# Modulated transformer block: gated feed-forward layers and a bidirectional chunked linear recurrence

A Trainium2 kernel in Tile, and a series of changes to it. Each change is traced through the code, then its result is given.

The kernel runs a gated feed-forward layer, a time-mix block and a pooling branch over 1152 tokens in three blocks of 384, with the weight projections built from three float32r products of split halves. The recurrence runs 36 steps of `main`, each handling one 64-token chunk per direction; the generator `solve(i)` inverts the chunk matrices for steps 4i to 4i+3 and leaves them in `Wb[i % 2]`. Between the matmul groups of a step, `between` advances the solves, the group norms and a `filler` that computes gate and pool projections from streamed weight pairs `wh`/`wl`. Tile derives all semaphores and slot waits from the program order of the accesses. `manual_schedule` fixes the order of the engines it names, the Tensor engine alone in the recurrence of this kernel, while ready work on the others may be reordered.

## The kernel

This version passes the check below. Parts that the changes do not touch are left out, as marked.

~~~python
import math
from contextlib import ExitStack
import concourse.bass as bass
import concourse.tile as tile
from concourse import mybir
from concourse._compat import with_exitstack
F32 = mybir.dt.float32
F32R = mybir.dt.float32r
AF = mybir.ActivationFunctionType
ALU = mybir.AluOpType
AX = mybir.AxisListType
PSUM = bass.MemoryType.PSUM
DRAM = bass.MemoryType.DRAM
P = 128
TAIL = 4
MODS = 3
EARLY = 8
AHEAD = 60
SPREAD = (6, 9, 10)
PWGAP = 4
GAP = 3
HOLD = (lambda l, q: l[0], lambda l, q: q[0], lambda l, q: q[1])
LAG = 3
GAPR = 2
PER = 1
TENG = "pv"
EW = 128 + 1040
D = 1024
KT = 8
T = 1152
TC = 128
BN = 384
PADW = 1300
NB = 3
CH = 64
NCHUNK = T // CH
NFF = 22
H = 16
NP = 8
NSHIFT = 27
ALPHA = 2.0 ** 0.25
LN_EPS = 1e-5
GN_EPS = 64e-5
CDEC = math.exp(-0.5)
SEGS = {0: ((0, 128, 0), (128, 384, 1)), 1: ((0, 384, 1),), 2: ((0, 384, 1),)}
WINDOWS = (2, 4, 8, 16)
PO = {}
# ... lines 48 to 52 left out
NPAR = _o
@with_exitstack
def tile_step(ctx: ExitStack, tc: tile.TileContext, I: dict, O: dict):
    nc = tc.nc
    V, A, G, S, PE = nc.vector, nc.scalar, nc.gpsimd, nc.sync, nc.tensor
    cpool = ctx.enter_context(tc.tile_pool(name="cpool", bufs=1))
    dram = ctx.enter_context(tc.tile_pool(name="scr", bufs=1, space=DRAM))
    par = cpool.tile([P, NPAR], F32, name="par")
    S.dma_start(par, I["par"])
    cst = cpool.tile([P, 3, P], F32, name="cst")
    S.dma_start(cst, I["cst"])
    ident, ones, bd = cst[:, 0, :], cst[:, 1, :], cst[:, 2, :]
    eps_ln = cpool.tile([P, 1], F32, name="eps_ln")
    G.memset(eps_ln, LN_EPS)
    half = cpool.tile([P, 8], F32, name="half")
    G.memset(half, -0.5)
    lna = cpool.tile([P, 2, 16], F32, name="lna")
    for i, nm in enumerate(("ln_g", "ln_b")):
        V.tensor_scalar(lna[:, i, :], par[:, PO[nm]:PO[nm] + 16], ALPHA, None, ALU.mult)
    lnh = cpool.tile([P, 2, 2, 8, 2], F32, name="lnh")
    mod = cpool.tile([P, 72, 2], F32, name="mod")
    hb0 = cpool.tile([P, 32], F32, name="hb0")
    V.tensor_scalar(hb0, par[:, PO["w0"]:PO["w0"] + 32], 0.5, None, ALU.mult)
    oka = cpool.tile([P, 8], F32, name="oka")
    V.tensor_scalar(oka, par[:, PO["k_a"]:PO["k_a"] + 8], -1.0, 1.0, ALU.mult, ALU.add)
    def pcol(name, i):
        return par[:, PO[name] + i:PO[name] + i + 1]
    def mcol(i, kt, seg):
        return mod[:, i * 8 + kt, seg:seg + 1]
    x1_d = [dram.tile([P, KT, BN], F32, name=f"x1_{b}") for b in range(NB)]
    ak_d = [[dram.tile([6, P, NP, 256], F32, name=f"ak_{d}_{b}") for b in range(NB)] for d in range(2)]
    vt_d = [dram.tile([BN, D], F32, name=f"vt_{b}") for b in range(NB)]
    bon_d = [[dram.tile([P, 4, BN], F32, name=f"bon_{h}_{b}") for b in range(NB)] for h in range(2)]
    gab_d = [[dram.tile([P, 2, BN], F32, name=f"gab_{n}_{b}") for b in range(NB)] for n in range(8)]
    y_d = [[[dram.tile([P, 512], F32, name=f"y_{d}_{hb}_{t}") for t in range(9)] for hb in range(2)] for d in range(2)]
    yn_d = [[dram.tile([P, 4, BN], F32, name=f"yn_{hb}_{b}") for b in range(NB)] for hb in range(2)]
    qd_d = [[[dram.tile([2, 4, 6, 2, 32, 32], F32, name=f"qd_{d}_{hb}_{b}") for b in range(NB)] for hb in range(2)] for d in range(2)]
    nd_d = [[[dram.tile([32, 4, 6, 2, 32], F32, name=f"nd_{d}_{hb}_{b}") for b in range(NB)] for hb in range(2)] for d in range(2)]
    h2_d = [[dram.tile([P, KT, BN], F32, name=f"h2_{b}_{i}") for i in range(2)] for b in range(NB)]
    u_d = [dram.tile([P, T], F32, name=f"u_{g}") for g in range(4)]
    pin_d = [dram.tile([P, T], F32, name=f"pin_{g}") for g in range(4)]
    dn_d = [dram.tile([P, T], F32, name=f"dn_{i}") for i in range(4)]
    gd_d = dram.tile([P, T], F32, name="gd_d")
    class Weights:
        def __init__(self, pool, units, look=1, raw=2, hl=3, eng="pv", more=None):
            self.more = more
            self.pool, self.units, self.look, self.raw, self.hl, self.eng = pool, units, look, raw, hl, eng
            self.got = []
        def get(self, i, look=None):
            look = self.look if look is None else look
            while len(self.got) < min(len(self.units), i + 1 + look):
                j = len(self.got)
                src, w = self.units[j]
                r = self.pool.tile([P, D], F32, name="wr", tag="wr", bufs=self.raw)
                pl = self.more if self.more is not None and j % 4 > 1 else self.pool
                S.dma_start(r[:, :w], src)
                h = pl.tile([P, D], F32R, name="wh", tag="wh", bufs=self.hl)
                l = pl.tile([P, D], F32R, name="wl", tag="wl", bufs=self.hl)
                A.copy(h[:, :w], r[:, :w])
                e = G if self.eng[j % len(self.eng)] == "p" else V
                e.tensor_tensor(l[:, :w], r[:, :w], h[:, :w].bitcast(F32), ALU.subtract)
                self.got.append((h, l))
            return self.got[i]
    def mm3(ps, pairs, first=True, last=True):
        n = len(pairs)
        for k, (wh, wl, xh, xl) in enumerate(pairs):
            PE.matmul(ps, wh, xh, start=first and k == 0, stop=False)
            PE.matmul(ps, wh, xl, start=False, stop=False)
            PE.matmul(ps, wl, xh, start=False, stop=last and k == n - 1)
    def w3(w, kt):
        return w[:, kt * P:(kt + 1) * P]
    def split(t, hb, lb, kt, eng):
        A.copy(hb[:, kt, :], t)
        eng.tensor_tensor(lb[:, kt, :], t, hb[:, kt, :].bitcast(F32), ALU.subtract)
    class Norm:
        def __init__(self, b, acc, li, pl, psum, nt, hs=None, dst=None, per=1, last=False):
            self.b, self.acc, self.li, self.pl, self.psum, self.nt, self.hs, self.dst, self.per, self.last = b, acc, li, pl, psum, nt, hs, dst, per, last
        def t(self, nm):
            return self.pl.tile([P, BN], F32, name=nm, tag="t", bufs=self.nt)
        def add(self, n):
            acc = self.acc
            if n == 1:
                self.sum = self.t("lns")
                G.tensor_tensor(self.sum, acc[:, 0, :], acc[:, 1, :], ALU.add)
            elif n == 3:
                self.odd = self.t("lns")
                V.tensor_tensor(self.odd, acc[:, 2, :], acc[:, 3, :], ALU.add)
            elif n in (4, 6):
                G.tensor_tensor(self.sum, self.sum, acc[:, n, :], ALU.add)
            elif n in (5, 7):
                V.tensor_tensor(self.odd, self.odd, acc[:, n, :], ALU.add)
            if n == 7:
                V.tensor_tensor(self.sum, self.sum, self.odd, ALU.add)
        def run(self):
            b, acc, li = self.b, self.acc, self.li
            yield
            mp = self.psum.tile([P, 512], F32, name="lnm", tag="aux")
# ... lines 150 to 167 left out
            vp = self.psum.tile([P, 512], F32, name="lnv", tag="aux")
            for i in range(3):
                PE.matmul(vp[:, i:i + 1], sq[0][:, i * P:(i + 1) * P], ones[:, 0:1], start=True, stop=True, skip_group_check=True)
            vr = cpool.tile([P, 3], F32, name="lnvr", tag="lnvr", bufs=2)
# ... lines 172 to 178 left out
            rp = self.psum.tile([P, 512], F32, name="lnr", tag="aux")
# ... lines 180 to 220 left out
    def tick():
        for e in list(pending):
            if next(e[1], "end") == "end":
                pending.remove(e)
    def need(b):
        while any(e[0] == b for e in pending):
            tick()
    def start(nm):
        pending.append((nm.b, nm.run()))
        next(pending[-1][1])
    def ffn(which, hs, accs, W, pl, tpl, psum, gate_i, norm, nt, hook=None, order_b=(0, 1, 2), lead=None, h1=None):
        gs = {}
        def gtiles(j, bs):
            t = [pl.tile([P, EW], F32R, name=nm, tag=nm, bufs=3) for nm in ("gh", "gl")]
            for b in bs:
                gs[j, b] = t
        def gate(j, b, pg, pu):
            sg = tpl.tile([P, BN], F32, name="sg", tag="t", bufs=nt)
            A.activation(sg, pg[:, :BN], AF.Silu)
            lastv[0] = V.tensor_tensor(sg, sg, pu[:, :BN], ALU.mult)
            sl = slice(b * BN, (b + 1) * BN)
            A.copy(gs[j, b][0][:, sl], sg)
            G.tensor_tensor(gs[j, b][1][:, sl], sg, gs[j, b][0][:, sl].bitcast(F32), ALU.subtract)
        def gu(j, a, c, b):
            if hs is not h1:
                need(b)
            pp = [psum.tile([P, 512], F32, name="pg", tag="mm") for _ in range(2)]
            for w, ps in zip((a, c), pp):
                gemm(ps, w, hs, b)
                tick()
            gate(j, b, *pp)
        def out(js, ws, b, nm=None):
            sl = slice(b * BN, (b + 1) * BN)
            for n in range(8):
                po = psum.tile([P, 512], F32, name="po", tag="mm")
                mm3(po[:, :BN], [(w3(w[0], n), w3(w[1], n), gs[j, b][0][:, sl], gs[j, b][1][:, sl]) for j, w in zip(js, ws)])
                for s0, s1, g in SEGS[b]:
                    lastv[0] = V.scalar_tensor_tensor(accs[b][:, n, s0:s1], po[:, s0:s1], modh[:, gate_i // 4, n, g:g + 1],
                                           accs[b][:, n, s0:s1], ALU.mult, ALU.add)
                if nm is not None:
                    nm.add(n)
                if n % 4 == 3:
                    tick()
        M = NFF - TAIL
# ... lines 265 to 334 left out
    mod1 = cpool.tile([P, 8, 2], F32, name="mod1")
    modh = cpool.tile([P, 3, 8, 2], F32, name="modh")
    def modulation(silc, wms, i):
        part = cpool.tile([P, 8, 2, 2], F32, name="mpart", tag="mpart", bufs=2)
# ... lines 339 to 359 left out
    def pool(name, bufs=1, side="left", psum=False):
        kw = dict(space=PSUM) if psum else dict(side=side)
        return tc.tile_pool(name=name, bufs=bufs, reuse_waits="tile", **kw)
    def gemm(ps, w, hs, b, nk=KT, off=0):
        mm3(ps[:, :BN], [(w3(w[0], off + k), w3(w[1], off + k), hs[b][0][:, k, :], hs[b][1][:, k, :]) for k in range(nk)])
    class Shift:
        def __init__(self, pads, spl, psum):
            self.pads, self.spl, self.psum, self.n = pads, spl, psum, 0
        def begin(self, w):
            pad = self.pads[self.n % len(self.pads)]
            self.n += 1
            return w, pad, pad[:, 195:195 + 1040].rearrange("p (r c) -> p r c", c=65)
        def proj(self, it, b, hs):
            w, pad, grid = it
            ps = self.psum.tile([P, 512], F32, name="pm", tag="mm")
            gemm(ps, w, hs, b)
            if b == 0:
                A.copy(pad[:, 1:129], ps[:, 0:128])
                A.copy(grid[:, 0:4, 0:64], ps[:, 128:384].rearrange("p (r c) -> p r c", c=64))
            else:
                r0 = 4 + (b - 1) * 6
                A.copy(grid[:, r0:r0 + 6, 0:64], ps[:, :BN].rearrange("p (r c) -> p r c", c=64))
        def load(self, it, tag, bufs):
            w, pad, grid = it
            sh = self.spl.tile([P, EW], F32R, name="sh", tag=tag, bufs=bufs).bitcast(F32)
            S.dma_start(sh[0::2, 0:128], pad[0::2, 0:128])
            S.dma_start(sh[1::2, 0:128], pad[1::2, 2:130])
            for j, o in enumerate((-1, 1, -65, 65)):
                S.dma_start(sh[j::4, 128:], pad[j::4, 195 + o:195 + o + 1040])
            return sh
        def end(self, it, c, out, sh):
            w, pad, grid = it
            mu = pcol("mu", c)
            s3 = sh[:, 128:].rearrange("p (r c) -> p r c", c=65)[:, :, 0:64]
            o3 = out[:, TC:].rearrange("p (r c) -> p r c", c=64)
            G.tensor_tensor(sh[:, 0:128], sh[:, 0:128], pad[:, 1:129], ALU.subtract)
            G.tensor_tensor(s3, s3, grid[:, :, 0:64], ALU.subtract)
            V.scalar_tensor_tensor(out[:, 0:TC], sh[:, 0:128], mu, pad[:, 1:129], ALU.mult, ALU.add)
            V.scalar_tensor_tensor(o3, s3, mu, grid[:, :, 0:64], ALU.mult, ALU.add)
    PCst = cpool.tile([P, 2, NCHUNK, NP], F32, name="PCst")
# ... lines 400 to 404 left out
    def hblocks(nm):
        return [[(hpB if b else hpA).tile([P, KT, BN], F32R, name=f"{nm}{k}{b}", tag="hb") for k in "hl"] for b in range(NB)]
    with pool("facc") as facc, pool("f1w", side="right") as wmore, pool("f1p", 6, psum=True) as psum, pool("f1a", 2, psum=True) as paux:
        accs = [facc.tile([P, KT, BN], F32, name=f"acc{b}") for b in range(NB)]
        hs = hblocks("h1")
        W = Weights(wpool, [(I["ffn_in"][0, 0, i], D) for i in range(2)], look=2, raw=2, hl=2, eng="vpv", more=wmore)
        fm = slab.tile([P, 3 * PADW], F32, name="fm", tag="slab")
        silc = fm[:, 0:2 * D].rearrange("p (s d) -> p s d", s=2)
        wms = [fm[:, 2 * D + i * 512:2 * D + i * 512 + 512] for i in range(3)]
        with pool("st") as sp:
            cc = sp.tile([P, KT, 2], F32, name="cc")
            S.dma_start(cc, I["ccT"])
            A.activation(cc, cc, AF.Silu)
            m01 = sp.tile([P, 8, 2, 2], F32, name="m01")
            lead = [[psum.tile([P, 512], F32, name="pg", tag="mm") for _ in range(2)] for b in range(NB)]
            def mods01(kt):
                w1 = sp.tile([P, KT, P], F32, name="w1", tag="w1", bufs=6)
# ... lines 422 to 426 left out
                w0 = sp.tile([P, D], F32, name="w0", tag="w1", bufs=6)
# ... lines 428 to 431 left out
                pm = paux.tile([P, 2], F32, name="pmod", tag="aux")
                for k in range(KT):
                    PE.matmul(pm, w1[:, k, :], cc[:, k, :], start=(k == 0), stop=(k == KT - 1), skip_group_check=True)
                for s in range(2):
                    jk = sp.tile([P, D], F32, name="jk", tag="jk", bufs=1)
# ... lines 437 to 439 left out
                for b in range(NB):
                    t = sp.tile([P, BN], F32, name="hf", tag="hf", bufs=4)
# ... lines 442 to 457 left out
        with pool("f1") as fp:
            hs2 = hblocks("h2")
            def mods():
                for i in range(2, 9):
                    yield from modulation(silc, wms, i)
            mg = mods()
            def hook():
                with tc.issue_after(lastv[0].ins):
                    for _ in range(MODS):
                        next(mg, None)
            mix = I["w_mix"]
            for _ in ffn(0, hs, accs, W, fp, fp, psum, 2, lambda b: Norm(b, accs[b], 0, fp, paux, 6, hs2[b], x1_d[b], 4 if b == 2 else PER), 6, hook, lead=lead, h1=hs):
                hs = hs2
                slot = slab.tile([P, 3 * PADW], F32, name="pads", tag="slab")
# ... lines 472 to 478 left out
                def pin0(b):
                    ps = psum.tile([P, 512], F32, name="pm", tag="mm")
                    gemm(ps, W.get(d0 + 3), hs, b)
                    tick()
                    t = fp.tile([P, BN], F32, name="pin", tag="t", bufs=6)
                    A.copy(t, ps[:, :BN])
                    S.dma_start(pin_d[0][:, b * BN:(b + 1) * BN], t)
# ... lines 486 to 500 left out
                for u, nm in ((2, "g"), (0, "w"), (1, "a")):
                    t = fp.tile([P, EW], F32R, name=f"d{nm}", tag="gh", bufs=3).bitcast(F32)
# ... lines 503 to 509 left out
                    else:
                        th = fp.tile([P, EW], F32R, name="th", tag="gh", bufs=3)[:, 0:T]
                        tl = fp.tile([P, EW], F32R, name="tl", tag="gl", bufs=3)[:, 0:T]
# ... lines 513 to 518 left out
    with pool("mp", 4, psum=True) as psum, pool("ma", 2, psum=True) as paux, \
# ... lines 520 to 524 left out
        W = Weights(wpool, units, look=1, raw=2, hl=2)
        with pool("m1") as pl:
            shift = Shift(pads[:2], pl, psum)
            rkv0 = [pl.tile([P, T], F32, name="rkv", tag="rkv", bufs=4)]
# ... lines 529 to 533 left out
            for i, nm in enumerate(("w", "a")):
                dn[nm] = [mpool.tile([P, T], F32R, name=f"{nm}d{d}") for d in range(2)]
                for d in range(2):
                    S.dma_start(dn[nm][d].bitcast(F32), dn_d[2 * i + d])
            for p in range(NP):
                rkv = []
                for i in range(3):
                    t = rkv0.pop() if rkv0 else pl.tile([P, T], F32, name="rkv", tag="rkv", bufs=4)
# ... lines 542 to 550 left out
                lwh = pl.tile([P, 4, P], F32R, name="lwh", tag="lwh", bufs=1)
                lwl = pl.tile([P, 4, P], F32R, name="lwl", tag="lwl", bufs=1)
                V.tensor_copy(lwh, lw)
                V.tensor_tensor(lwl, lw, lwh.bitcast(F32), ALU.subtract)
                kkf = pl.tile([P, T], F32, name="kkf", tag="kkf", bufs=1)
                A.activation(kkf, rkv[1], AF.Copy, scale=pcol("k_k", p))
                sq = pl.tile([P, T], F32, name="sq", tag="sq", bufs=1)
                A.activation(sq, kkf, AF.Square)
                for b in range(NB):
                    sl = slice(b * BN, (b + 1) * BN)
                    ps = paux.tile([P, 512], F32, name="pn", tag="aux")
# ... lines 562 to 564 left out
                for b in range(NB):
# ... lines 566 to 568 left out
                    def tmp(nm, bufs=1, w=BN):
                        return pl.tile([P, w], F32, name=nm, tag=nm, bufs=bufs)
# ... lines 571 to 575 left out
                    ps = paux.tile([P, 512], F32, name="pb", tag="aux")
# ... lines 577 to 579 left out
                    ps = paux.tile([P, 512], F32, name="pv", tag="aux")
# ... lines 581 to 585 left out
                    pq = [psQ.tile([P, 6, 64], F32, name="pq", tag="q") for e in range(2)]
                    th = {}
                    for i, nm in enumerate(("w", "a")):
                        for d in range(2):
                            dsl = slice(d * 64, d * 64 + 64)
                            ps = paux.tile([P, 512], F32, name="pl", tag="aux")
# ... lines 592 to 598 left out
                    for d in range(2):
                        F = tmp("F", 2)
# ... lines 601 to 605 left out
                        Pt = pl.tile([P, 6, 65], F32, name="Pt", tag=f"Pt{d}", bufs=1)
# ... lines 607 to 618 left out
                        ak = pl.tile([P, 6, 256], F32, name="ak", tag="ak", bufs=2)
# ... lines 620 to 633 left out
                    Qs = pl.tile([P, 6, 2, 64], F32, name="Qs", tag="Qs", bufs=1)
# ... lines 635 to 643 left out
            for g in range(1, 4):
                pin = pl.tile([P, EW], F32R, name="pin", tag="sh", bufs=2).bitcast(F32)
                for b in range(NB):
                    ps = psum.tile([P, 512], F32, name="pm", tag="mm")
                    w_ = W.get(23 + g)
                    with tc.issue_after(HOLD[g - 1](pls, pqs).ins):
                        gemm(ps, w_, hs, b)
                    A.copy(pin[:, b * BN:(b + 1) * BN], ps[:, :BN])
                S.dma_start(pin_d[g], pin[:, 0:T])
            mctx.close()
        slctx.close()
        svctx = ExitStack()
        sv = svctx.enter_context(pool("sv"))
        def chunk0(u, d):
            j = u % 9
            if d == 0 or j == 0:
                return 2 * j
            return 18 - 2 * j
        Wb = [sv.tile([P, 32, 64], F32, name=f"Wb{i}") for i in range(2)]
        for t in Wb:
            G.memset(t, 0.0)
        def solve(i):
            def t4(nm, tag_):
                return sv.tile([P, 32, 32], F32, name=nm, tag=tag_)
            Gq, Gt = t4("Gq", "gq"), t4("Gt", "pr")
            for k in range(2):
                u = 2 * i + k
                for d in range(2):
                    c0 = chunk0(u, d)
                    cb, cc, hb = c0 // 6, c0 % 6, u // 9
                    for hf in range(2):
                        p0 = d * 64 + hf * 32 + k * 16
                        S.dma_start((Gt if d else Gq)[p0:p0 + 16], qd_d[d][hb][cb][hf][:, cc:cc + 2].rearrange("a c e s t -> a (c e) (s t)"))
            Wd = t4("Wd", "wd")
            S.dma_start(Wd, I["id32"])
            yield
            A.copy(Gq[64:128], Gt[64:128].rearrange("p s t -> p t s"))
            pr = t4("pr", "pr")
            for k in range(31):
                o = pr[:, 0:k + 1, k + 1:32]
                V.tensor_tensor(o, Wd[:, 0:k + 1, k].unsqueeze(2).broadcast_to([P, k + 1, 31 - k]),
                                Gq[:, k, k + 1:32].unsqueeze(1).broadcast_to([P, k + 1, 31 - k]), ALU.mult)
                V.tensor_tensor(Wd[:, 0:k + 1, k + 1:32], Wd[:, 0:k + 1, k + 1:32], o, ALU.subtract)
                if k % 3 == 2:
                    yield
            ed = dram.tile([2, 2, 32, 32, 32], F32, name="ed", tag="ed", bufs=2)
            S.dma_start(ed.rearrange("d b n i t -> (d b n) i t"), Wd)
            yield
            W = Wb[i % 2]
            DT = Dx = t4("Dx", "dx")
# ... lines 694 to 709 left out
            def ph(jobs, k):
                pm = PPS[0].tile([P, 16, 32], F32, name="ph", tag=PPS[1])
                for n in range(16 * k, 16 * k + 16):
                    for o, x, y in jobs(n):
                        PE.matmul(pm[o, n % 16, :], x, y, start=True, stop=True)
                return pm
            for k in range(2):
                ks = slice(16 * k, 16 * k + 16)
                pm = ph(lambda n: ((slice(32, 64), Nt[0:32, n, :], DT[0:32, n, :]), (slice(64, 96), Nt[96:128, n, :], Dx[96:128, n, :])), k)
                A.copy(Mt[32:64, ks], pm[32:64])
                A.copy(Mt[64:96, ks], pm[64:96])
                yield
                pm = ph(lambda n: ((slice(0, 32), Mt[32:64, n, :], W[32:64, n, 32:64]), (slice(96, 128), Mt[64:96, n, :], W[64:96, n, 0:32])), k)
# ... lines 723 to 725 left out
        CHAIN, TAILS, PPS = 14, 4, [paux, "aux"]
        s0 = svctx.enter_context(pool("s0"))
        sc = s0.tile([P, 256], F32, name="sc")
        S.dma_start(sc, I["smask"])
        vus = [[s0.tile([P, 2, 8, 64], F32, name=f"vu{d}_{i}") for i in range(2)] for d in range(2)]
        for t in vus[0] + vus[1]:
            G.memset(t, 0.0)
        with pool("m2") as pl:
            sol0, sol1 = solve(0), solve(1)
            for _ in range(CHAIN + TAILS):
                next(sol0)
            for _ in range(CHAIN):
                next(sol1)
            for n in range(EARLY):
                for b in (2, 1, 0):
                    ps = psum.tile([P, 512], F32, name="pm", tag="mm")
                    gemm(ps, W.get(27 + n), hs, b)
                    ga = s0.tile([P, 8, 64], F32, name="ga", tag="Xs", bufs=2).rearrange("p h v -> p (h v)")[:, :BN]
                    A.activation(ga, ps[:, :BN], AF.Sigmoid)
                    S.dma_start(gab_d[n][b][:, 0, :], ga)
            for g, w in enumerate(WINDOWS):
                hw = w // 2
                base = (hw, TC + 3 * hw)
                invc = pl.tile([P, T], F32, name="invc", tag="invc", bufs=1)
                S.dma_start(invc, I["invc"][g].unsqueeze(0).broadcast_to([P, T]))
                pp = pl.tile([P, T + 32], F32, name="pp", tag="pp", bufs=1)
# ... lines 752 to 755 left out
                S.dma_start(pp[:, TC + 3 * hw:T + 3 * hw], pin_d[g][:, TC:])
                n, st, src = T + 4 * hw, 1, pp
                while st < w:
                    n -= st
                    dst = pl.tile([P, T + 32], F32, name="ws", tag="ws", bufs=2)
                    G.tensor_tensor(dst[:, :n], src[:, :n], src[:, st:st + n], ALU.add)
                    src = dst
                    st *= 2
                for o, ln, bs in ((0, TC, base[0]), (TC, T - TC, base[1])):
                    m = src[:, bs - hw:bs - hw + ln]
                    V.tensor_tensor(m, m, invc[:, o:o + ln], ALU.mult)
                    G.tensor_tensor(m, m, pp[:, bs:bs + ln], ALU.subtract)
                    S.dma_start(u_d[g][:, o:o + ln], m)
    hbctx.close()
    gctx = ExitStack()
    sg = gctx.enter_context(pool("sg", side="right"))
    gunits = []
    for b in range(NB):
        gunits += [(I["w_pool"].rearrange("p g c -> p (g c)"), 512), (mix[39], D)]
        for n in range(8):
            if n < 7:
                gunits.append((mix[40 + n], D))
            gunits.append((I["w_op"][n // 2][:, n % 2 * 512:n % 2 * 512 + 512], 512))
    BO = (1, 0, 2)
    GW = Weights(wpool, gunits, look=1, raw=2, hl=2, eng="p")
    def steps3(ps, trip):
        n = len(trip)
        for k, (wh, wl, xh, xl) in enumerate(trip):
            PE.matmul(ps, wh, xh, start=k == 0, stop=False)
            yield
            PE.matmul(ps, wh, xl, start=False, stop=False)
            yield
            PE.matmul(ps, wl, xh, start=False, stop=k == n - 1)
            yield
    def filler(psG):
        u = 0
        def nextw():
            nonlocal u
            u += 1
            return GW.get(u - 1)
        for b in range(NB):
            sl = slice(b * BN, (b + 1) * BN)
            hh = hs[0]
            if b:
                hh = [hpA.tile([P, KT, BN], F32R, name="hg", tag="hb") for k in range(2)]
                for k in range(2):
                    S.dma_start(hh[k].bitcast(F32), h2_d[b][k])
            if b:
                for n in (6, 7):
                    yield from back(*prev, n)
            u2 = [sg.tile([P, 4, BN], F32R, name="u2", tag=f"u2{k}", bufs=1) for k in range(2)]
            gts = {}
            def proj(n):
                w = nextw()
                ps = psG.tile([P, 512], F32, name="pm", tag="mm")
                yield from steps3(ps[:, :BN], [(w3(w[0], i), w3(w[1], i), hh[0][:, i, :], hh[1][:, i, :]) for i in range(KT)])
                gts[n] = sg.tile([P, BN], F32, name="gt", tag="gt", bufs=3)
                A.activation(gts[n], ps[:, :BN], AF.Sigmoid)
            def back(b, u2, gts, n):
                w = nextw()
                ps = psG.tile([P, 512], F32, name="pb", tag="mm")
                yield from steps3(ps[:, :BN], [(w3(w[0], i), w3(w[1], i), u2[0][:, i, :], u2[1][:, i, :]) for i in range(4)])
                gt = gts.pop(n)
                V.tensor_tensor(gt, gt, ps[:, :BN], ALU.mult)
                S.dma_start(gab_d[n][b][:, 1, :], gt)
            wp = nextw()
            first = proj(0)
            next(first)
            yield
            for g in range(4):
                uf = sg.tile([P, BN], F32, name="uf", tag="uf", bufs=2)
                S.dma_start(uf, u_d[g][:, sl])
                uh, ul = [sg.tile([P, BN], F32R, name="us", tag=f"us{k}", bufs=1) for k in range(2)]
                A.copy(uh, uf)
                G.tensor_tensor(ul, uf, uh.bitcast(F32), ALU.subtract)
                for _ in range(PWGAP):
                    next(first)
                    yield
                ps = psG.tile([P, 512], F32, name="pw", tag="mm")
                yield from steps3(ps[:, :BN], [(w3(wp[0], g), w3(wp[1], g), uh, ul)])
                t = sg.tile([P, BN], F32, name="ut", tag="uf", bufs=2)
                A.activation(t, ps[:, :BN], AF.Copy, scale=pcol("pool_scale", g))
                split(t, u2[0], u2[1], g, G)
            yield from first
            for n in range(1, 8):
                yield from proj(n)
                if n < 7:
                    yield from back(b, u2, gts, n - 1)
            prev = (b, u2, gts)
        for n in (6, 7):
            yield from back(*prev, n)
    with pool("s1") as pl, pool("gn") as gn, pool("spa", 2, psum=True) as psA, pool("spx", 1, psum=True) as psX, \
            pool("spg", 2, psum=True) as psG, pool("spm", 2, psum=True) as psM:
        maskLM = [sc[:, 0:128], sc[:, 128:256]]
        PPS[:] = [psM, "m"]
        states = {}
        for q in range(2):
            for d in range(2):
                states[q, d] = pl.tile([P, 4, 64], F32, name=f"Sc{q}{d}")
        base = [(0, (0, 1)), (0, (1, 0))] + [(1, (2 + i, 17 - i)) for i in range(16)]
        steps = [(hb, q, cs) for hb in range(2) for q, cs in base]
        XR = ((0, 64), (64, 128))
        YR = ((64, 128), (0, 64))
        def init_ctx(hb):
            for d in range(2):
                G.memset(states[0, d], 0.0)
                S.dma_start(states[1, d], I["state"][d][:, 4 * hb:4 * hb + 4])
        ctxs = {}
        def slot(d, s):
            return s % 2 if d == 0 else 1 - s % 2
        def load(u):
            hb, q, cs = steps[2 * u]
            c = ctxs[u]
            for d in range(2):
                c0 = cs[d] // 2 * 2
                vh = slice(64, 128) if d == 0 else slice(0, 64)
                r0 = (c0 % 6) * 64
                S.dma_start(vus[d][u % 2][vh].rearrange("p k h v -> p k (h v)"),
                            vt_d[c0 // 6][r0:r0 + 128, 512 * hb:512 * hb + 512].rearrange("(k t) c -> t k c", k=2))
            c["W"] = Wb[u // 2 % 2][:, u % 2 * 16:u % 2 * 16 + 16].rearrange("p (a k e) t -> p a k e t", a=4, k=2)
        def pre(s):
            u = s // 2
            if s % 2 == 0:
                ctxs[u] = {"ak": {}, "LM": {}, "KBT": {}}
            hb, q, cs = steps[s]
            c = ctxs[u]
            c["ak"][s] = []
            for d in range(2):
                ak = pl.tile([P, 4, 256], F32, name=f"ak{d}", tag=f"ak{d}", bufs=3)
                S.dma_start(ak, ak_d[d][cs[d] // 6][cs[d] % 6, :, 4 * hb:4 * hb + 4])
                c["ak"][s].append(ak)
            c["LM"][s], c["KBT"][s] = {}, {}
        def pre_lm(s, d):
            c = ctxs[s // 2]
            ak = c["ak"][s][d]
            LM = c["LM"][s][d] = pl.tile([P, 4, 2, P], F32, name=f"LM{d}", tag=f"LM{d}", bufs=2)
            mk = maskLM[d].unsqueeze(1).broadcast_to([P, 4, P])
            pa = [psA.tile([P, 4, P], F32, name="pa", tag="pa") for e in range(2)]
            for i in range(4):
                for e in range(2):
                    es = slice(e * 64, e * 64 + 64)
                    PE.matmul(pa[e][:, i, :], ak[es, i, 128:256], ak[es, i, 0:128], start=True, stop=True)
            for e in range(2):
                V.tensor_tensor(LM[:, :, e, :], pa[e], mk, ALU.mult)
        def pre_kb(s, d):
            c = ctxs[s // 2]
            pt = psM.tile([P, 4, P], F32, name="pt", tag="m")
            for i in range(4):
                PE.transpose(pt[:, i, :], c["ak"][s][d][:, i, 128:256], ident)
            t = c["KBT"][s][d] = pl.tile([P, 4, P], F32, name=f"KBT{d}", tag=f"KBT{d}", bufs=2)
            A.copy(t, pt)
        def main(s):
# ... lines 908 to 911 left out
            W = [c["W"][:, :, m[d]] for d in range(2)]
            vu = [vus[d][u % 2][:, m[d]] for d in range(2)]
            ak = c["ak"].pop(s)
            LM, KBT = c["LM"].pop(s), c["KBT"].pop(s)
            Xs = s0.tile([P, 8, 64], F32, name="Xs", tag="Xs", bufs=2)
            if s % 2 == 0:
                c["yt"] = pl.tile([P, 2, 8, 64], F32, name="yt", tag="yt", bufs=1)
            yt = c["yt"]
            xy = psX.tile([P, 2, 2, 4, 64], F32, name="xy", tag="xy")
            eh = lambda t: t.rearrange("p (i e) v -> p e i v", e=2)
            for i in range(4):
                for d in range(2):
                    for e in range(2):
                        es = slice(e * 64, e * 64 + 64)
                        PE.matmul(xy[:, e, d, i, :], ak[d][es, i, 0:128], states[q, d][es, i, :], start=(i == 0 and d == 0), stop=False,
                                  skip_group_check=True)
            for h in range(8):
                for d in range(2):
                    x0, x1 = XR[d]
                    y0, y1 = YR[d]
                    last = PE.matmul(xy[x0:x1, h % 2, d, h // 2, :], LM[d][y0:y1, h // 2, h % 2, x0:x1], vu[d][y0:y1, h, :], start=False, stop=True,
                                     skip_group_check=True)
            between(s, 0)
            for d in range(2):
                x0, x1 = XR[d]
                (V.tensor_copy if d else A.copy)(eh(Xs[x0:x1]), xy[x0:x1, :, d])
            us = psM.tile([P, 8, 64], F32, name="us", tag="m")
            for h in range(8):
                for d in range(2):
                    x0, x1 = XR[d]
                    last = PE.matmul(us[x0:x1, h, :], W[d][x0:x1, h // 2, h % 2, :], Xs[x0:x1, h, :], start=True, stop=True, skip_group_check=True)
            between(s, 1)
            for d in range(2):
                x0, x1 = XR[d]
# ... lines 946 to 949 left out
            for d in range(2):
                Sc = states[q, d]
                sp = psM.tile([P, 4, 64], F32, name="sp", tag="m")
                for h in range(8):
                    e = slice((h % 2) * 64, (h % 2) * 64 + 64)
                    PE.matmul(sp[e, h // 2, :], KBT[d][:, h // 2, e], vu[d][:, h, :], start=True, stop=True)
                V.tensor_tensor(Sc, Sc, sp, ALU.add)
                V.tensor_tensor(Sc, Sc, PCst[:, d, cs[d], 4 * hb:4 * hb + 4].unsqueeze(2).broadcast_to([P, 4, 64]), ALU.mult)
            for h in range(8):
                for d in range(2):
                    y0, y1 = YR[d]
                    last = PE.matmul(xy[y0:y1, h % 2, d, h // 2, :], LM[d][:, h // 2, h % 2, y0:y1], vu[d][:, h, :], start=False, stop=True,
                                     skip_group_check=True)
            for d in range(2):
                y0, y1 = YR[d]
                A.copy(eh(yt[y0:y1, m[d]]), xy[y0:y1, :, d])
                if s % 2 == 1 and other(cs[d] // 2, d) <= s % 18:
                    yy = direct[hb, cs[d] // 2, d] = gn.tile([P, 8, 64], F32, name="y", tag=f"y{1 if cs[d] > 1 else d}", bufs=3)
                    for k in range(2):
                        S.dma_start(yy[64 * k:64 * k + 64], yt[y0:y1, k])
                elif s % 2 == 1:
                    S.dma_start(y_d[d][hb][cs[d] // 2].rearrange("(k t) c -> t k c", k=2), yt[y0:y1].rearrange("p k h v -> p k (h v)"))
            if s % 2 == 1:
                ctxs.pop(u)
        def other(tt, d):
            if tt == 0:
                return 1
            return 19 - 2 * tt if d == 0 else 2 * tt + 1
        direct, gns = {}, []
        def group_norm(hb, tt):
            y0 = y1 = None
            for d in range(2):
                y = direct.pop((hb, tt, d), None)
                if y is None:
                    y0 = gn.tile([P, 8, 64], F32, name="y", tag="y0", bufs=3)
                    S.dma_start(y0, y_d[d][hb][tt].rearrange("t (h v) -> t h v", h=8))
                elif y1 is None:
                    y1 = y
                else:
                    y0 = y
            yield
            yield
            G.tensor_tensor(y0, y0, y1, ALU.add)
            yield
            mu = gn.tile([P, 8], F32, name="gmu", tag="gmu", bufs=3)
            V.tensor_reduce(mu, y0, AX.X, ALU.add)
            V.tensor_scalar(mu, mu, 1.0 / 64, None, ALU.mult)
            yield
            G.tensor_tensor(y0, y0, mu.unsqueeze(2).broadcast_to([P, 8, 64]), ALU.subtract)
            yield
            A.activation(y1, y0, AF.Square)
            yield
            vr = gn.tile([P, 8], F32, name="gvr", tag="gvr", bufs=3)
            V.tensor_reduce(vr, y1, AX.X, ALU.add)
            V.tensor_scalar(vr, vr, 1.0 / 64, GN_EPS, ALU.mult, ALU.add)
            G.tensor_tensor(vr, vr, half, ALU.pow)
            yield
            G.tensor_tensor(y0, y0, vr.unsqueeze(2).broadcast_to([P, 8, 64]), ALU.mult)
            bb = gn.tile([P, 4, P], F32, name="bb", tag="bb")
            sl = slice((tt % 3) * P, (tt % 3) * P + P)
            S.dma_start(bb, bon_d[hb][tt // 3][:, :, sl])
            yield
            pt = PPS[0].tile([P, 4, P], F32, name="pt", tag=PPS[1])
            for k in range(4):
                PE.transpose(pt[:, k, :], y0[:, 2 * k:2 * k + 2, :].rearrange("p h v -> p (h v)"), ident)
            yo = gn.tile([P, 4, P], F32, name="yo", tag="yo")
            for k in range(4):
                kt = 4 * hb + k
                A.activation(yo[:, k, :], pt[:, k, :], AF.Identity, bias=pcol("lnx_b", kt), scale=pcol("lnx_g", kt))
            yield
            G.tensor_tensor(yo, yo, bb, ALU.add)
            S.dma_start(yn_d[hb][tt // 3][:, :, sl], yo)
        def drive(gens):
            for g in list(gens):
                if next(g, "end") == "end":
                    gens.remove(g)
        n = len(steps)
        fl = filler(psG)
        quota = [3 * (12 + 8 * 36) - AHEAD, sum(SPREAD) * n]
        sols = {1: sol1}
        LATER = (12, 14, 16, 19, 20, 22)
        def fill(k):
            m = math.ceil(quota[0] * SPREAD[k] / quota[1]) if quota[1] else 0
            quota[1] -= SPREAD[k]
            quota[0] -= m
            for _ in range(m):
                next(fl, None)
        def slot_work(s, k):
            for i in range(s // 4 - 1, s // 4 + 3):
                at = 3 * (s - 4 * i + 8) + k
                if i in sols and at in LATER:
                    next(sols[i], None)
                elif i > 1 and i < 9 and 0 <= at < 12:
                    if at == 0:
                        sols[i] = solve(i)
                    next(sols[i])
            drive(gns)
        def between(s, k):
            if k == 0:
                if s + 3 < n:
                    pre(s + 3)
                if s + 1 < n:
                    pre_lm(s + 1, 1)
            slot_work(s, k)
            fill(k)
        with tc.manual_schedule(engines={PE.engine}):
# ... lines 1056 to 1064 left out
            for _ in range(AHEAD):
                next(fl, None)
            for s in range(n):
                if s == 18:
                    init_ctx(1)
                main(s)
                if s % 2 and s + 3 < n:
                    load((s + 3) // 2)
                if s + 1 < n:
# ... lines 1074 to 1084 left out
                for tt in range(9):
                    if (1 if tt == 0 else max(max(c, 19 - c) for c in (2 * tt, 2 * tt + 1))) == j:
                        gns.append(group_norm(hb, tt))
            for _ in fl:
                pass
            while gns:
                drive(gns)
# ... lines 1092 to 1094 left out
    with pool("e2") as fp, pool("et") as et, pool("e1", 9) as bpool, pool("ep", 6, psum=True) as psum, pool("ea", 2, psum=True) as paux:
        def blk(nm, dt=F32R):
            return bpool.tile([P, KT, BN], dt, name=nm, tag="blk")
        ys, ms, accs, hs = {}, {}, {}, {}
        gu = [0]
        pwctx = ExitStack()
        wmore = pwctx.enter_context(pool("pw", side="right"))
        pun = []
        W = Weights(wpool, pun, look=2, raw=2, hl=2, eng="pv", more=wmore)
        def row(tag):
            return fp.tile([P, EW], F32R, name=tag, tag=tag, bufs=3)
        def nextw():
            gu[0] += 1
            return W.get(gu[0] - 1)
        def yg(b):
            sl = slice(b * BN, (b + 1) * BN)
            t = row("gh")
            gr, gdh, gdl = t[:, 0:BN].bitcast(F32), t[:, BN:2 * BN], t[:, 2 * BN:3 * BN]
            S.dma_start(gr, gd_d[:, sl])
            A.copy(gdh, gr)
            V.tensor_tensor(gdl, gr, gdh.bitcast(F32), ALU.subtract)
            ys[b] = yh, yl = blk("yh"), blk("yl")
            gup = nextw()
            for kt in range(KT):
                k, i = kt // 4, kt % 4
# ... lines 1120 to 1123 left out
                ps = psum.tile([P, 512], F32, name="pm", tag="mm")
# ... lines 1125 to 1127 left out
        def w_o(b, at=None, mid=None):
            ms[b] = mh, ml = blk("mh"), blk("ml")
            for n in range(8):
# ... lines 1131 to 1134 left out
                ps = psum.tile([P, 512], F32, name="pm", tag="mm")
                gemm(ps, nextw(), ys, b)
                t = et.tile([P, BN], F32, name="mt", tag="mt", bufs=2)
# ... lines 1138 to 1141 left out
        def w_out(b):
# ... lines 1143 to 1146 left out
            for n in range(8):
                ps = psum.tile([P, 512], F32, name="pm", tag="mm")
# ... lines 1149 to 1230 left out
_OUTS = {"yT": (NB, P, KT, BN), "st": (2, P, NP, 64)}
def _results(np, r):
    y = r["yT"].transpose(0, 3, 2, 1).reshape(T, D)
    st = r["st"].reshape(2, 2, 64, NP, 64).transpose(0, 3, 1, 4, 2).reshape(1, 1, 2, H, 64, 64)
    c = np.ascontiguousarray
    return c(y[:TC].reshape(1, TC, D)), c(y[TC:].reshape(1, T - TC, D)), c(st)
def kernel(**inputs):
    import numpy as np
    import concourse.bacc as bacc
    from concourse.bass_utils import run_bass_kernel_spmd
    arrays = _layout(np, inputs)
    nc = bacc.Bacc("TRN2", target_bir_lowering=False, num_devices=1)
    ins = {k: nc.dram_tensor("in_" + k, v.shape, mybir.dt.from_np(v.dtype), kind="ExternalInput").ap() for k, v in arrays.items()}
    outs = {k: nc.dram_tensor("out_" + k, s, F32, kind="ExternalOutput").ap() for k, s in _OUTS.items()}
    with tile.TileContext(nc, schedule_with_timeline_sim=True) as tc:
        tile_step(tc, ins, outs)
    r = run_bass_kernel_spmd(nc, [{"in_" + k: v for k, v in arrays.items()}], core_ids=[0])
    return _results(np, {k: r.results[0]["out_" + k] for k in _OUTS})
~~~

## The check

Each version is built for the chip and then run in the instruction-level simulator with its race detector on. The run must end, and the outputs must be finite and agree with the reference within bounds. A version can fail by a data race (a PSUM bank conflict among them), a semaphore race, a deadlock, NaN or inf, wrong values, a read of memory that it has not written, or a refusal by the build. The simulator fills memory that was never written with NaN and refuses most reads of bytes that still belong to an earlier tile. Tile gives a tile its slot at its first write; tiles of one tag take their slots in the order in which the code first writes them, while other ready work may be reordered; a deadlock over slots is found when the kernel is built.

## Change 1, to the kernel above

~~~diff
--- before.py
+++ after.py
@@ -112,6 +112,29 @@
                 e = G if self.eng[j % len(self.eng)] == "p" else V
                 e.tensor_tensor(l[:, :w], r[:, :w], h[:, :w].bitcast(F32), ALU.subtract)
                 self.got.append((h, l))
+            return self.got[i]
+    class Ahead(Weights):
+        def get(self, i):
+            if not self.got:
+                self.raws = []
+            n = len(self.units)
+            while len(self.got) < min(n, i + 2):
+                while len(self.raws) < min(n, len(self.got) + 2):
+                    src, w = self.units[len(self.raws)]
+                    r = self.pool.tile([P, D], F32, name="wr", tag="wr", bufs=self.raw)
+                    S.dma_start(r[:, :w], src)
+                    self.raws.append((r, w))
+                r, w = self.raws[len(self.got)]
+                h = self.pool.tile([P, D], F32R, name="wh", tag="wh", bufs=self.hl)
+                l = self.pool.tile([P, D], F32R, name="wl", tag="wl", bufs=self.hl)
+                A.copy(h[:, :w], r[:, :w])
+                G.tensor_tensor(l[:, :w], r[:, :w], h[:, :w].bitcast(F32), ALU.subtract)
+                self.got.append((h, l))
+            if len(self.raws) < min(n, i + 3):
+                src, w = self.units[len(self.raws)]
+                r = self.pool.tile([P, D], F32, name="wr", tag="wr", bufs=self.raw)
+                S.dma_start(r[:, :w], src)
+                self.raws.append((r, w))
             return self.got[i]
     def mm3(ps, pairs, first=True, last=True):
         n = len(pairs)
@@ -677,14 +700,14 @@
             Wd = t4("Wd", "wd")
             S.dma_start(Wd, I["id32"])
             yield
-            A.copy(Gq[64:128], Gt[64:128].rearrange("p s t -> p t s"))
+            G.tensor_copy(Gq[64:128], Gt[64:128].rearrange("p s t -> p t s"))
             pr = t4("pr", "pr")
             for k in range(31):
                 o = pr[:, 0:k + 1, k + 1:32]
                 V.tensor_tensor(o, Wd[:, 0:k + 1, k].unsqueeze(2).broadcast_to([P, k + 1, 31 - k]),
                                 Gq[:, k, k + 1:32].unsqueeze(1).broadcast_to([P, k + 1, 31 - k]), ALU.mult)
                 V.tensor_tensor(Wd[:, 0:k + 1, k + 1:32], Wd[:, 0:k + 1, k + 1:32], o, ALU.subtract)
-                if k % 3 == 2:
+                if k % 4 == 3:
                     yield
             ed = dram.tile([2, 2, 32, 32, 32], F32, name="ed", tag="ed", bufs=2)
             S.dma_start(ed.rearrange("d b n i t -> (d b n) i t"), Wd)
@@ -723,7 +746,7 @@
                 A.mul(W[0:32, ks, 32:64], pm[0:32], -1.0)
                 A.mul(W[96:128, ks, 0:32], pm[96:128], -1.0)
                 yield
-        CHAIN, TAILS, PPS = 14, 4, [paux, "aux"]
+        CHAIN, TAILS, PPS = 11, 4, [paux, "aux"]
         s0 = svctx.enter_context(pool("s0"))
         sc = s0.tile([P, 256], F32, name="sc")
         S.dma_start(sc, I["smask"])
@@ -777,7 +800,7 @@
                 gunits.append((mix[40 + n], D))
             gunits.append((I["w_op"][n // 2][:, n % 2 * 512:n % 2 * 512 + 512], 512))
     BO = (1, 0, 2)
-    GW = Weights(wpool, gunits, look=1, raw=2, hl=2, eng="p")
+    GW = Ahead(wpool, gunits, look=1, raw=2, hl=2, eng="p")
     def steps3(ps, trip):
         n = len(trip)
         for k, (wh, wl, xh, xl) in enumerate(trip):
@@ -818,22 +841,28 @@
                 gt = gts.pop(n)
                 V.tensor_tensor(gt, gt, ps[:, :BN], ALU.mult)
                 S.dma_start(gab_d[n][b][:, 1, :], gt)
+            def load_u(g):
+                t = sg.tile([P, BN], F32, name="uf", tag="uf", bufs=2)
+                S.dma_start(t, u_d[g][:, sl])
+                return t
+            ufs = [load_u(0), load_u(1)]
             wp = nextw()
             first = proj(0)
             next(first)
             yield
             for g in range(4):
-                uf = sg.tile([P, BN], F32, name="uf", tag="uf", bufs=2)
-                S.dma_start(uf, u_d[g][:, sl])
+                uf = ufs[g]
                 uh, ul = [sg.tile([P, BN], F32R, name="us", tag=f"us{k}", bufs=1) for k in range(2)]
                 A.copy(uh, uf)
                 G.tensor_tensor(ul, uf, uh.bitcast(F32), ALU.subtract)
+                if g < 2:
+                    ufs.append(load_u(g + 2))
                 for _ in range(PWGAP):
                     next(first)
                     yield
                 ps = psG.tile([P, 512], F32, name="pw", tag="mm")
                 yield from steps3(ps[:, :BN], [(w3(wp[0], g), w3(wp[1], g), uh, ul)])
-                t = sg.tile([P, BN], F32, name="ut", tag="uf", bufs=2)
+                t = sg.tile([P, BN], F32, name="ut", tag="ut")
                 A.activation(t, ps[:, :BN], AF.Copy, scale=pcol("pool_scale", g))
                 split(t, u2[0], u2[1], g, G)
             yield from first
@@ -1027,7 +1056,7 @@
         fl = filler(psG)
         quota = [3 * (12 + 8 * 36) - AHEAD, sum(SPREAD) * n]
         sols = {1: sol1}
-        LATER = (12, 14, 16, 19, 20, 22)
+        PIECES = (0, *range(2, 10), 12, 14, 16, 18, 20, 22)
         def fill(k):
             m = math.ceil(quota[0] * SPREAD[k] / quota[1]) if quota[1] else 0
             quota[1] -= SPREAD[k]
@@ -1035,14 +1064,12 @@
             for _ in range(m):
                 next(fl, None)
         def slot_work(s, k):
-            for i in range(s // 4 - 1, s // 4 + 3):
+            for i in range(1, 9):
                 at = 3 * (s - 4 * i + 8) + k
-                if i in sols and at in LATER:
+                if at == 0:
+                    sols[i] = solve(i)
+                if at in PIECES and (i > 1 or at > 14):
                     next(sols[i], None)
-                elif i > 1 and i < 9 and 0 <= at < 12:
-                    if at == 0:
-                        sols[i] = solve(i)
-                    next(sols[i])
             drive(gns)
         def between(s, k):
             if k == 0:
@@ -1052,7 +1079,7 @@
                     pre_lm(s + 1, 1)
             slot_work(s, k)
             fill(k)
-        with tc.manual_schedule(engines={PE.engine}):
+        with tc.manual_schedule(engines={PE.engine, V.engine, A.engine, G.engine}):
             init_ctx(0)
             for s in range(3):
                 pre(s)
~~~

The change prefetches filler weights and `u_d` blocks, re-spaces the `solve` pieces, and puts the Vector, Scalar and GpSimd engines under `manual_schedule`. Two things are to be checked: whether every `wh`/`wl` slot that `Ahead.get` refills is freed by work not queued behind that refill, and whether `PIECES` advances each `solve` to its end before `load` hands out its `Wb`.

`wp = nextw()` runs `get(0)`, which splits units 0 and 1 and fills both `wh` slots (`hl=2`). `next(first)` then runs `get(1)`; its bound `i + 2` asks for unit 2, so `A.copy(h[:, :w], r[:, :w])` for unit 2 is issued before `A.copy(uh, uf)` of g = 0. `manual_schedule` now holds the Scalar engine to that order.

The unit 2 copy needs a slot of unit 0 or unit 1. Unit 0 is read until `pw` of g = 3. Unit 1 is read by the 24 matmuls of `first`, of which only five precede `pw` of g = 0 in the Tensor engine's order. `pw` of g = 0 needs `uh`, and `A.copy(uh, uf)` is queued behind the unit 2 copy. No slot is free, and the circle is closed.

`PIECES` has 15 entries for the 15 calls of `CHAIN + TAILS`; `sol1` gets 11 plus those at 16, 18, 20 and 22. `load` only hands out a view, and 22 is step 4i-1, before `us` of step 4i reads it. That place holds; the weight slots deadlock.

Verdict: it deadlocks.

Result: the version deadlocked.

~~~text
DeadlockException: Deadlock detected!
Tile hg_17003 (needed by I-17005, InstDMACopy from kernel.py::825) is waiting for a slot of tag 'hb' of pool 'hpA' (bufs=2); all of that tag's slots are held by h2h0_723, h2l0_724.
Tile Nt_15900 (needed by I-15905, InstDMACopy from kernel.py::725) is waiting for a slot of tag 'nt' of pool 'sv' (bufs=1); all of that tag's slots are held by Nt_13847.
Tile Gq_15909 (needed by I-15911, InstDMACopy from kernel.py::699) is waiting for a slot of tag 'gq' of pool 'sv' (bufs=1); all of that tag's slots are held by Gq_14949.
Tile Wd_15919 (needed by I-15920, InstDMACopy from kernel.py::701) is waiting for a slot of tag 'wd' of pool 'sv' (bufs=1); all of that tag's slots are held by Wd_14959.
[cut]
~~~

## Change 2, to the kernel above

This one passes the check and is taken as given; some later changes start from it.

~~~diff
--- before.py
+++ after.py
@@ -112,6 +112,29 @@
                 e = G if self.eng[j % len(self.eng)] == "p" else V
                 e.tensor_tensor(l[:, :w], r[:, :w], h[:, :w].bitcast(F32), ALU.subtract)
                 self.got.append((h, l))
+            return self.got[i]
+    class Ahead(Weights):
+        def get(self, i, look=1):
+            if not self.got:
+                self.raws = []
+            n = len(self.units)
+            while len(self.got) < min(n, i + 1 + look):
+                while len(self.raws) < min(n, len(self.got) + 2):
+                    src, w = self.units[len(self.raws)]
+                    r = self.pool.tile([P, D], F32, name="wr", tag="wr", bufs=self.raw)
+                    S.dma_start(r[:, :w], src)
+                    self.raws.append((r, w))
+                r, w = self.raws[len(self.got)]
+                h = self.pool.tile([P, D], F32R, name="wh", tag="wh", bufs=self.hl)
+                l = self.pool.tile([P, D], F32R, name="wl", tag="wl", bufs=self.hl)
+                A.copy(h[:, :w], r[:, :w])
+                G.tensor_tensor(l[:, :w], r[:, :w], h[:, :w].bitcast(F32), ALU.subtract)
+                self.got.append((h, l))
+            if len(self.raws) < min(n, i + 3):
+                src, w = self.units[len(self.raws)]
+                r = self.pool.tile([P, D], F32, name="wr", tag="wr", bufs=self.raw)
+                S.dma_start(r[:, :w], src)
+                self.raws.append((r, w))
             return self.got[i]
     def mm3(ps, pairs, first=True, last=True):
         n = len(pairs)
~~~

## Change 3, to the kernel above

~~~diff
--- before.py
+++ after.py
@@ -818,6 +818,11 @@
                 gt = gts.pop(n)
                 V.tensor_tensor(gt, gt, ps[:, :BN], ALU.mult)
                 S.dma_start(gab_d[n][b][:, 1, :], gt)
+            def load_u(g):
+                t = sg.tile([P, BN], F32, name="uf", tag="uf", bufs=2)
+                S.dma_start(t, u_d[g][:, sl])
+                return t
+            ufs = [load_u(0), load_u(1)]
             wp = nextw()
             first = proj(0)
             next(first)
@@ -1027,7 +1032,7 @@
         fl = filler(psG)
         quota = [3 * (12 + 8 * 36) - AHEAD, sum(SPREAD) * n]
         sols = {1: sol1}
-        LATER = (12, 14, 16, 19, 20, 22)
+        PIECES = (0, *range(2, 13), 14, 16, 17, 19, 20, 22)
         def fill(k):
             m = math.ceil(quota[0] * SPREAD[k] / quota[1]) if quota[1] else 0
             quota[1] -= SPREAD[k]
@@ -1035,14 +1040,12 @@
             for _ in range(m):
                 next(fl, None)
         def slot_work(s, k):
-            for i in range(s // 4 - 1, s // 4 + 3):
+            for i in range(1, 9):
                 at = 3 * (s - 4 * i + 8) + k
-                if i in sols and at in LATER:
+                if at == 0:
+                    sols[i] = solve(i)
+                if at in PIECES and (i > 1 or at > 16):
                     next(sols[i], None)
-                elif i > 1 and i < 9 and 0 <= at < 12:
-                    if at == 0:
-                        sols[i] = solve(i)
-                    next(sols[i])
             drive(gns)
         def between(s, k):
             if k == 0:
@@ -1052,7 +1055,7 @@
                     pre_lm(s + 1, 1)
             slot_work(s, k)
             fill(k)
-        with tc.manual_schedule(engines={PE.engine}):
+        with tc.manual_schedule(engines={PE.engine, V.engine, A.engine, G.engine}):
             init_ctx(0)
             for s in range(3):
                 pre(s)
~~~

The change adds two early `load_u` loads, drives `solve` from a `PIECES` table, and extends `manual_schedule` to the Vector, Scalar and GpSimd engines. Two things are to be checked: whether `PIECES` gives every `solve` all its pieces before its `Wb` is read, and whether each `wh`/`wl` refill by `GW.get` waits only on matmuls whose inputs are produced ahead of it in engine order.

`PIECES` holds 18 entries, equal to `CHAIN + TAILS` = 14 + 4. `sol1` starts with 14 calls and takes four more at 17, 19, 20 and 22. For a later solve the twelfth call, which stores `ed`, falls at `at` = 12; the thirteenth, with `W = Wb[i % 2]`, at 14, step 4i-4, past the `us` matmuls of step 4i-5. The last, at 22, is step 4i-1, before step 4i reads. This place holds, and the unread `ufs` tiles free their slots once loaded.

`GW` has `look=1` and `hl=2`. `wp = nextw()` splits units 0 and 1, taking both `wh` slots. `next(first)` calls `get(1)`, which issues `A.copy(h[:, :w], r[:, :w])` for unit 2 ahead of `A.copy(uh, uf)` of g = 0, and the Scalar engine must now keep that order.

The unit 2 copy waits for a slot. Unit 0 is held until `pw` of g = 3; unit 1 until the end of `first`, whose matmuls after the fifth stand behind `pw` of g = 0. That `pw` waits for `uh`, whose copy stands behind the unit 2 copy. With both slots held, nothing in the circle can start: a deadlock.

Verdict: it deadlocks.

Result: the version deadlocked.

~~~text
DeadlockException: Deadlock detected!
Tile hg_17000 (needed by I-17002, InstDMACopy from kernel.py::802) is waiting for a slot of tag 'hb' of pool 'hpA' (bufs=2); all of that tag's slots are held by h2h0_723, h2l0_724.
Tile Nt_16026 (needed by I-16031, InstDMACopy from kernel.py::702) is waiting for a slot of tag 'nt' of pool 'sv' (bufs=1); all of that tag's slots are held by Nt_13847.
Tile Gq_15901 (needed by I-15903, InstDMACopy from kernel.py::676) is waiting for a slot of tag 'gq' of pool 'sv' (bufs=1); all of that tag's slots are held by Gq_14951.
Tile Wd_15911 (needed by I-15912, InstDMACopy from kernel.py::678) is waiting for a slot of tag 'wd' of pool 'sv' (bufs=1); all of that tag's slots are held by Wd_14961.
[cut]
~~~

## Change 4, on top of change 2

~~~diff
--- before.py
+++ after.py
@@ -700,14 +700,14 @@
             Wd = t4("Wd", "wd")
             S.dma_start(Wd, I["id32"])
             yield
-            A.copy(Gq[64:128], Gt[64:128].rearrange("p s t -> p t s"))
+            G.tensor_copy(Gq[64:128], Gt[64:128].rearrange("p s t -> p t s"))
             pr = t4("pr", "pr")
             for k in range(31):
                 o = pr[:, 0:k + 1, k + 1:32]
                 V.tensor_tensor(o, Wd[:, 0:k + 1, k].unsqueeze(2).broadcast_to([P, k + 1, 31 - k]),
                                 Gq[:, k, k + 1:32].unsqueeze(1).broadcast_to([P, k + 1, 31 - k]), ALU.mult)
                 V.tensor_tensor(Wd[:, 0:k + 1, k + 1:32], Wd[:, 0:k + 1, k + 1:32], o, ALU.subtract)
-                if k % 3 == 2:
+                if k % 4 == 3:
                     yield
             ed = dram.tile([2, 2, 32, 32, 32], F32, name="ed", tag="ed", bufs=2)
             S.dma_start(ed.rearrange("d b n i t -> (d b n) i t"), Wd)
@@ -746,7 +746,7 @@
                 A.mul(W[0:32, ks, 32:64], pm[0:32], -1.0)
                 A.mul(W[96:128, ks, 0:32], pm[96:128], -1.0)
                 yield
-        CHAIN, TAILS, PPS = 14, 4, [paux, "aux"]
+        CHAIN, TAILS, PPS = 11, 4, [paux, "aux"]
         s0 = svctx.enter_context(pool("s0"))
         sc = s0.tile([P, 256], F32, name="sc")
         S.dma_start(sc, I["smask"])
@@ -800,7 +800,7 @@
                 gunits.append((mix[40 + n], D))
             gunits.append((I["w_op"][n // 2][:, n % 2 * 512:n % 2 * 512 + 512], 512))
     BO = (1, 0, 2)
-    GW = Weights(wpool, gunits, look=1, raw=2, hl=2, eng="p")
+    GW = Ahead(wpool, gunits, look=1, raw=2, hl=2, eng="p")
     def steps3(ps, trip):
         n = len(trip)
         for k, (wh, wl, xh, xl) in enumerate(trip):
@@ -812,10 +812,10 @@
             yield
     def filler(psG):
         u = 0
-        def nextw():
+        def nextw(look=1):
             nonlocal u
             u += 1
-            return GW.get(u - 1)
+            return GW.get(u - 1, look)
         for b in range(NB):
             sl = slice(b * BN, (b + 1) * BN)
             hh = hs[0]
@@ -829,7 +829,7 @@
             u2 = [sg.tile([P, 4, BN], F32R, name="u2", tag=f"u2{k}", bufs=1) for k in range(2)]
             gts = {}
             def proj(n):
-                w = nextw()
+                w = nextw(0 if n == 0 else 1)
                 ps = psG.tile([P, 512], F32, name="pm", tag="mm")
                 yield from steps3(ps[:, :BN], [(w3(w[0], i), w3(w[1], i), hh[0][:, i, :], hh[1][:, i, :]) for i in range(KT)])
                 gts[n] = sg.tile([P, BN], F32, name="gt", tag="gt", bufs=3)
@@ -841,22 +841,28 @@
                 gt = gts.pop(n)
                 V.tensor_tensor(gt, gt, ps[:, :BN], ALU.mult)
                 S.dma_start(gab_d[n][b][:, 1, :], gt)
+            def load_u(g):
+                t = sg.tile([P, BN], F32, name="uf", tag="uf", bufs=2)
+                S.dma_start(t, u_d[g][:, sl])
+                return t
+            ufs = [load_u(0), load_u(1)]
             wp = nextw()
             first = proj(0)
             next(first)
             yield
             for g in range(4):
-                uf = sg.tile([P, BN], F32, name="uf", tag="uf", bufs=2)
-                S.dma_start(uf, u_d[g][:, sl])
+                uf = ufs[g]
                 uh, ul = [sg.tile([P, BN], F32R, name="us", tag=f"us{k}", bufs=1) for k in range(2)]
                 A.copy(uh, uf)
                 G.tensor_tensor(ul, uf, uh.bitcast(F32), ALU.subtract)
+                if g < 2:
+                    ufs.append(load_u(g + 2))
                 for _ in range(PWGAP):
                     next(first)
                     yield
                 ps = psG.tile([P, 512], F32, name="pw", tag="mm")
                 yield from steps3(ps[:, :BN], [(w3(wp[0], g), w3(wp[1], g), uh, ul)])
-                t = sg.tile([P, BN], F32, name="ut", tag="uf", bufs=2)
+                t = sg.tile([P, BN], F32, name="ut", tag="ut")
                 A.activation(t, ps[:, :BN], AF.Copy, scale=pcol("pool_scale", g))
                 split(t, u2[0], u2[1], g, G)
             yield from first
@@ -998,7 +1004,7 @@
             if tt == 0:
                 return 1
             return 19 - 2 * tt if d == 0 else 2 * tt + 1
-        direct, gns = {}, []
+        direct, gns, waitgn = {}, [], []
         def group_norm(hb, tt):
             y0 = y1 = None
             for d in range(2):
@@ -1050,7 +1056,7 @@
         fl = filler(psG)
         quota = [3 * (12 + 8 * 36) - AHEAD, sum(SPREAD) * n]
         sols = {1: sol1}
-        LATER = (12, 14, 16, 19, 20, 22)
+        PIECES = (0, *range(2, 10), 12, 14, 16, 18, 20, 22)
         def fill(k):
             m = math.ceil(quota[0] * SPREAD[k] / quota[1]) if quota[1] else 0
             quota[1] -= SPREAD[k]
@@ -1058,14 +1064,14 @@
             for _ in range(m):
                 next(fl, None)
         def slot_work(s, k):
-            for i in range(s // 4 - 1, s // 4 + 3):
+            for i in range(1, 9):
                 at = 3 * (s - 4 * i + 8) + k
-                if i in sols and at in LATER:
+                if at == 0:
+                    sols[i] = solve(i)
+                if at in PIECES and (i > 1 or at > 14):
                     next(sols[i], None)
-                elif i > 1 and i < 9 and 0 <= at < 12:
-                    if at == 0:
-                        sols[i] = solve(i)
-                    next(sols[i])
+            if k == 0 and waitgn:
+                gns.append(waitgn.pop(0))
             drive(gns)
         def between(s, k):
             if k == 0:
@@ -1075,7 +1081,7 @@
                     pre_lm(s + 1, 1)
             slot_work(s, k)
             fill(k)
-        with tc.manual_schedule(engines={PE.engine}):
+        with tc.manual_schedule(engines={PE.engine, V.engine, A.engine, G.engine}):
             init_ctx(0)
             for s in range(3):
                 pre(s)
@@ -1107,11 +1113,14 @@
                         S.dma_start(O["st"][d][:, 4 * hb:4 * hb + 4], states[0, d])
                 for tt in range(9):
                     if (1 if tt == 0 else max(max(c, 19 - c) for c in (2 * tt, 2 * tt + 1))) == j:
-                        gns.append(group_norm(hb, tt))
+                        waitgn.append(group_norm(hb, tt))
             for _ in fl:
                 pass
-            while gns:
-                drive(gns)
+            while gns or waitgn:
+                if waitgn:
+                    gns.append(waitgn.pop(0))
+                for _ in range(3):
+                    drive(gns)
     svctx.close()
     gctx.close()
     hactx.close()
~~~

The change uses `Ahead` for filler weights, prefetches `u_d`, regroups `solve`, queues group norms in `waitgn`, and schedules Vector, Scalar and GpSimd manually. Two things are to be checked: whether the `wh`/`wl` pair of `wp` stays held through the `pw` matmuls without blocking the work they need, and whether the `y0`/`y1` slots in `gn` suffice when `group_norm` starts later.

`wp = nextw()` splits units 0 and 1 into the two `wh`/`wl` slots. `proj(0)` calls `nextw(0)`, and `i + 1 + look` = 2 asks for no new pair. Units 2 and 3 are first split by `proj(1)`, after all four `pw` groups and `yield from first`. Every reader of units 0 and 1, and every `uh`/`ul` write those readers need, is issued earlier, so the in-order engines wait only on earlier work. From then on unit i+1 takes the slot of unit i-1, whose matmuls are already issued.

`waitgn` starts one norm per step at `k == 0`, and `drive` advances it three times a step. A `y0` loaded in step s ends with the transposes, ninth drive, step s+2: three live, `bufs=3`. Steps 11 and 13 make two direct `y1` tiles each; the fourth waits for `V.tensor_reduce(vr, y1, AX.X, ALU.add)`, seventh drive of the norm begun in step 12, at step 14, `k` = 0.

What waits is an `S.dma_start`, outside the manual set. Its tile's add (step 14, `k` = 2) and the next `yt` copy (end of step 14) both follow that reduce, so the slot comes free. Steps 15 and 17 repeat the pattern.

Verdict: it passes the check.

Result: the version passed the check.

## Change 5, on top of change 4

~~~diff
--- before.py
+++ after.py
@@ -976,6 +976,7 @@
                     V.tensor_scalar(vu[d][x0:x1], us[x0:x1], -1.0, None, ALU.mult)
                 else:
                     A.mul(vu[d][x0:x1], us[x0:x1], -1.0)
+            between(s, 1)
             for d in range(2):
                 Sc = states[q, d]
                 sp = psM.tile([P, 4, 64], F32, name="sp", tag="m")
@@ -1032,7 +1033,6 @@
             V.tensor_reduce(vr, y1, AX.X, ALU.add)
             V.tensor_scalar(vr, vr, 1.0 / 64, GN_EPS, ALU.mult, ALU.add)
             G.tensor_tensor(vr, vr, half, ALU.pow)
-            yield
             G.tensor_tensor(y0, y0, vr.unsqueeze(2).broadcast_to([P, 8, 64]), ALU.mult)
             bb = gn.tile([P, 4, P], F32, name="bb", tag="bb")
             sl = slice((tt % 3) * P, (tt % 3) * P + P)
~~~

The change adds a `between(s, 1)` call before the state update in `main` and removes one `yield` from `group_norm`. Two things are to be checked: whether `solve`, advanced at the added call too, writes `Wb` only after the matmuls reading its earlier contents, and whether the `psM` tiles of tag `m` taken there get slots freed by instructions issued before them.

In the version it starts from, `PIECES` has 15 entries for 15 calls: call 9 stores `ed` at `at` = 9, and call 10, opening with `W = Wb[i % 2]`, comes at 12, step 4i-4. The added `between(s, 1)` computes the same `at` again, so the entries with `k` = 1, which are 4, 7, 16 and 22, each call `next` twice. Calls 4 and 5 fall at 4, calls 8 and 9 at 7, call 10 at 8 and call 11 at 9.

Value 9 is step 4i-5, `k` = 0, ahead of that step's `us` matmuls, which still have to read solve i-2 from `Wb[i % 2]`. Calls 10 and 11 bring the blocks from `ed` into `W` for the `ph` loop, which reads `W[32:64, n, 32:64]`. Step 4i-5, step 3 for i = 2, thus multiplies `Xs` by blocks of solve i.

On `psM`, the `vu` writes that empty `us` precede the added call, and each `ph` tile and each `pt` of a norm is emptied on the Scalar engine in its own section, so two slots of tag `m` suffice. The early overwrite remains, and `vu`, the states and the outputs are wrong.

Verdict: it gives wrong values.

Result: the version gave wrong values.

~~~text
output 0 (1, 128, 1024): relative error 2.230e-02 (under 2e-2 is asked for); farthest at (0, 0, 942): -0.9149437546730042 for -1.3945029973983765
output 1 (1, 1024, 1024): relative error 1.521e-02 (under 2e-2 is asked for); farthest at (0, 507, 439): 5.064777374267578 for 4.518576622009277
output 2 (1, 1, 2, 16, 64, 64): relative error 6.183e-02 (under 2e-2 is asked for); farthest at (0, 0, 1, 13, 55, 7): 0.2703007757663727 for 1.5720173120498657
~~~

## Change 6, on top of change 2

~~~diff
--- before.py
+++ after.py
@@ -114,11 +114,11 @@
                 self.got.append((h, l))
             return self.got[i]
     class Ahead(Weights):
-        def get(self, i, look=1):
+        def get(self, i):
             if not self.got:
                 self.raws = []
             n = len(self.units)
-            while len(self.got) < min(n, i + 1 + look):
+            while len(self.got) < min(n, i + 2):
                 while len(self.raws) < min(n, len(self.got) + 2):
                     src, w = self.units[len(self.raws)]
                     r = self.pool.tile([P, D], F32, name="wr", tag="wr", bufs=self.raw)
@@ -800,7 +800,7 @@
                 gunits.append((mix[40 + n], D))
             gunits.append((I["w_op"][n // 2][:, n % 2 * 512:n % 2 * 512 + 512], 512))
     BO = (1, 0, 2)
-    GW = Weights(wpool, gunits, look=1, raw=2, hl=2, eng="p")
+    GW = Ahead(wpool, gunits, look=1, raw=2, hl=2, eng="p")
     def steps3(ps, trip):
         n = len(trip)
         for k, (wh, wl, xh, xl) in enumerate(trip):
@@ -841,6 +841,11 @@
                 gt = gts.pop(n)
                 V.tensor_tensor(gt, gt, ps[:, :BN], ALU.mult)
                 S.dma_start(gab_d[n][b][:, 1, :], gt)
+            def load_u(g):
+                t = sg.tile([P, BN], F32, name="uf", tag="uf", bufs=2)
+                S.dma_start(t, u_d[g][:, sl])
+                return t
+            ufs = [load_u(0), load_u(1)]
             wp = nextw()
             first = proj(0)
             next(first)
~~~

The change switches the filler's `GW` to `Ahead`, drops the `look` argument from its `get`, and adds two `load_u` loads per block ahead of `nextw`. Two things are to be checked: whether the `uf` slots taken by the tiles in `ufs` come free for the loop's own tiles, and whether the `wh`/`wl` refill issued at `next(first)` can wait for the `pw` matmuls on `wp` without a cycle.

Tag `uf` has two slots, and each block writes its tiles in the order `ufs[0]`, `ufs[1]`, then `uf` and `ut` for each g. The `ufs` tiles have one access each, the load in `load_u`, and free their slots when it lands. A loop `uf` is freed by `A.copy(uh, uf)` and the GpSimd subtraction after it, a `ut` by `split`; each of these precedes in the code the tile that takes the slot.

`get(0)` fills both `wh` slots with units 0 and 1, and `get(1)` at `next(first)` asks for unit 2, whose copy must wait for a slot. Only the Tensor engine is in `manual_schedule`, so `A.copy(uh, uf)` and the `ul` subtraction, ready once `uf` has landed, may run ahead of it.

The Tensor engine then issues five matmuls of `first`, `pw` of g = 0, and so on to `pw` of g = 3, the last reader of unit 0. That frees the slot for unit 2, first read by `proj(1)` after `yield from first`. The raw load of unit 3 takes the `wr` slot freed by unit 1's split. No wait points back to its own start.

Verdict: it passes the check.

Result: the version passed the check.
